# A change to a kernel

A Trainium2 kernel in raw Bass. Each change is traced through the code before it is run; then its result is given, and at the end why.

## The inputs

From the reference program:

~~~python
D_MODEL = 1024
BATCH = 1
SEQ = 256
DEPTH = 2
CTX_LEN = 256
GRID_W = 64
RET_HEADS = 4
RET_DK = 128
RET_DV = 128
RET_W = RET_HEADS * RET_DV
RET_CHUNK = 128
NA_HEADS = 8
NA_DH = 64
NA_W = NA_HEADS * NA_DH
NA_WIN_ROWS = 8
NA_WIN_COLS = 16
NA_ROW_BLOCK = 8
GQA_HEADS = 8
GQA_KV_HEADS = 2
GQA_DH = 64
GQA_W = GQA_HEADS * GQA_DH
GQA_KV_W = GQA_KV_HEADS * GQA_DH
Q_BLOCK = 128
ROPE_THETA = 10000.0
EPS = 1e-6
N_BRANCH = 3
IN_SPLITS = (RET_W, RET_W, RET_W, RET_W, NA_W, NA_W, NA_W, NA_W, GQA_W, GQA_KV_W, GQA_KV_W, GQA_W, N_BRANCH * D_MODEL)
IN_COLS = 4 * RET_W + 4 * NA_W + 2 * GQA_W + 2 * GQA_KV_W + N_BRANCH * D_MODEL
N_MIXERS = 2
N_A = (DEPTH + 1) // 2
N_B = DEPTH // 2
D_FF = 2816
LRU_WIDTH = D_MODEL
LRU_HEADS = 16
LRU_HEAD_DIM = LRU_WIDTH // LRU_HEADS
LRU_C = 8.0
CONV_WIDTH = 4
SG_WIDTH = D_MODEL
SG_HEADS = 8
SG_HEAD_DIM = SG_WIDTH // SG_HEADS
CHUNK = 128
NORM_EPS = 1e-6
_drawn_inputs = setup_inputs
def setup_inputs(seed=0):
    out = dict(first_inputs(seed))
    for name, value in second_inputs(seed + 1).items():
        if name != "x":
            out[name + "_2"] = value
    return out
def setup_inputs(seed=0):
    import zlib
    import numpy as np
    out = dict(_drawn_inputs(seed))
    spreads = {}
    factors = {'norm_w': 2.894,
     'ret_gn_w': 5.487,
     'na_rpb': 8.0,
     'q_norm_w': 8.0,
     'k_norm_w': 8.0,
     'rec_gate_a_b_2': 60.81,
     'rec_gate_x_b_2': 32.919,
     'sg_v_norm_2': 3.601}
    for name, (base, spread) in spreads.items():
        noise = np.random.default_rng([zlib.crc32(name.encode()), seed]).standard_normal(out[name].shape)
        drawn = base * np.exp(spread * noise) if base else spread * noise
        out[name] = jnp.asarray(drawn.astype(out[name].dtype))
    for name, factor in factors.items():
        out[name] = (out[name] * factor).astype(out[name].dtype)
    return out
~~~

## The kernel

This version passes the check below. Parts that the changes do not touch are left out, as marked.

~~~python
from contextlib import ExitStack
import numpy as np
import concourse.bass as bass
from concourse import mybir
F32 = mybir.dt.float32
F32R = mybir.dt.float32r
ALU = mybir.AluOpType
ACT = mybir.ActivationFunctionType
AX_X = mybir.AxisListType.X
P = 128
D = 1024
KC = D // P
SEQ = 256
BOTH = 2 * SEQ
DEPTH = 2
GRID_W = 64
# ... lines 17 to 20 left out
DH = 64
RPB_COLS = 31
D_FF = 2816
FC = D_FF // P
EPS = 1e-6
RAW = 6
SPLIT = 3
# ... lines 28 to 35 left out
    for layer in range(DEPTH):
        ada = [("ada", 0, n) for n in range(16, 24)] + [("ada", 1, n) for n in range(24)] if layer == 0 else []
# ... lines 38 to 55 left out
    for layer in range(DEPTH):
# ... lines 57 to 79 left out
        cols = slice(P * n, P * n + P)
        if kind == "ada":
            out[t] = column_tile(a["ada_w"][layer], cols)
        elif kind in ("gq", "gg"):
            out[t] = column_tile(a["w_in"][layer], IN_AT[kind] + GQA_COLS[n])
        elif kind in IN_AT:
# ... lines 86 to 88 left out
        elif kind in ("w_na_o", "w_ret_o"):
# ... lines 90 to 92 left out
        elif kind in ("ffn_g", "ffn_u"):
# ... lines 94 to 157 left out
def lay_out_bias(rpb):
    pad = np.pad(rpb, ((0, 0), (0, 0), (0, 0), (GRID_W - 16, GRID_W - 16)))
    shifted = np.stack([pad[..., GRID_W - 1 - q:2 * GRID_W - 1 - q] for q in range(GRID_W)], axis=3)
    by_row = np.stack([shifted[:, :, 5 - r:11 - r] for r in range(2)], axis=2)
# ... lines 162 to 174 stand in the diff
        self.dc, self.evac, self.f, self.first_half = dc, evac, f, first_half
        self.g, self.gate, self.h, self.half_n = g, gate, h, half_n
        self.hp, self.j, self.job, self.k = hp, j, job, k
        self.key_at, self.keys, self.layer, self.live = key_at, keys, layer, live
        self.m, self.m_n, self.mixer, self.norm = m, m_n, mixer, norm
        self.o_use, self.outs, self.part, self.s_use = o_use, outs, part, s_use
        self.slot, self.sq, self.src, self.t = slot, sq, src, t
        self.t_use, self.t_uses, self.tile, self.turn = t_use, t_uses, tile, turn
        self.u, self.up, self.what = u, up, what
class Schedule:
    def __init__(self):
        self.steps = []
        self.counts = {}
        self.uses = {}
        self.tile = 0
        self.half = 0
        self.background = []
        self.due = []
        self.bn = 0
    def count(self, kind):
        n = self.counts.get(kind, 0)
        self.counts[kind] = n + 1
        return n
    def use(self, bank):
        n = self.uses.get(bank, 0)
        self.uses[bank] = n + 1
        return n
    def add(self, kind, **fields):
        step = Step(kind=kind, n=self.count(kind), **fields)
        self.steps.append(step)
        return step
# ... lines 206 to 222 left out
    def product(self, what, src, n, blocks=KC, parts=(3, 3, 2), **fields):
        kind = TILES[self.tile][0]
        assert kind == what, (kind, what, self.tile)
        first_half = blocks < KC and self.half == 0
        job = Step(kind="job", n=self.use("G"), tile=self.tile, src=src, cols=n, blocks=blocks, what=what,
                   first_half=first_half, half_n=self.count("half") if first_half else None, **fields)
        base = 0 if blocks == KC else 4 * self.half
        if base == 0:
            self.split_ahead(self.tile)
        at = 0
# ... lines 233 to 242 left out
def schedule_layer(s, layer, h_norm):
    live = BOTH if layer == 0 else SEQ
    blocks = live // P
    groups = []
    first = {"h": h_norm}
    def src():
        return dict(src="h", norm=first.pop("h", None))
    def proj(what, n):
        return s.product(what, n=n, **src())
# ... lines 252 to 254 left out
        job = proj(name, BOTH)
# ... lines 256 to 263 left out
    def gate(name, g):
        job = proj(name, live)
        g.gate = s.add("gate", job=job, g=g, cols=live)
# ... lines 267 to 272 left out
        units = []
# ... lines 274 to 281 left out
        g.units = units
# ... lines 283 to 316 left out
        g.bias = s.add("bias", g=g)
# ... lines 318 to 323 left out
    ada = list(range(16, 24)) + [24 + n for n in range(24)] if layer == 0 else []
# ... lines 325 to 345 left out
        for dc in (2 * q, 2 * q + 1):
# ... lines 347 to 350 left out
        for i, dc in enumerate((2 * q, 2 * q + 1)):
# ... lines 352 to 363 left out
        job = proj(name, n)
# ... lines 365 to 392 left out
    norm = new_norm(s, live if layer == 0 else SEQ)
# ... lines 394 to 461 stand in the diff
    for n in range(KC):
        job = s.product("rec_y", n=SEQ, src="h", norm=None)
        s.add("rec_y", job=job, c=n)
        s.add("rec_decay", c=n)
    for n in range(KC):
        s.add("rec_root", c=n)
# ... lines 468 to 503 stand in the diff
    return (0 if i == 0 else 3 * i - 1) + (which == "u")
def block_kernel(nc, weights, params, consts, tokens, rpb, gate_a, gate_x, spatial, spatial_b, out):
# ... lines 506 to 508 left out
    with ctx:
        def sb(name, shape, dt=F32, stack=None):
            return (stack or ctx).enter_context(nc.sbuf_tensor(name, shape, dt))
        def sem(name):
            return ctx.enter_context(nc.semaphore(name))
# ... lines 514 to 517 left out
        h_hi = sb("h_hi", [P, KC, BOTH], F32R)
        h_lo = sb("h_lo", [P, KC, BOTH], F32R)
# ... lines 520 to 523 left out
        ada = sb("ada", [P, DEPTH, 24, 2])
        ada_a = sb("ada_a", [P, KC, 2])
        eps = sb("eps", [P, 1])
# ... lines 527 to 531 left out
        square = sb("square", [P, 2, BOTH])
        rstd = sb("rstd", [P, BOTH])
        scaled = sb("scaled", [P, 2, BOTH])
# ... lines 535 to 537 left out
        def C_(name):
            at = CONST_AT[name]
            return con[:, at:at + dict(CONSTS)[name]]
# ... lines 541 to 547 left out
        bias = hb("bias", [P, 2, 2, 6 * GRID_W])
# ... lines 549 to 574 left out
        mean_var = hb("mean_var", [P, 4, 2])
# ... lines 576 to 581 stand in the diff
        hid_lo = sb("hid_lo", [P, 2, SEQ], F32R)
# ... lines 583 to 585 left out
        rows_out = sb("rows_out", [P, 2, D])
        mixer = ExitStack()
        r_pad = sb("r_pad", [P, KC, SEQ + 3], stack=mixer)
# ... lines 589 to 591 left out
        y_act = sb("y_act", [P, KC, SEQ], stack=mixer)
# ... lines 593 to 595 left out
        sg_v = sb("sg_v", [P, KC, SEQ], stack=mixer)
        sg_u = sb("sg_u", [P, KC, SEQ], stack=mixer)
# ... lines 598 to 602 left out
        bank = [ctx.enter_context(nc.psum_tensor(f"bank{i}", [P, 512], F32)) for i in range(8)]
        G, S, T, O, M = bank[0:2], bank[2:4], bank[4:6], bank[6], bank[7]
# ... lines 605 to 607 left out
        tile_used = sem("tile_used")
        half_used = sem("half_used")
        g_free = [sem("g_free0"), sem("g_free1")]
        s_full, s_free = sem("s_full"), [sem("s_free0"), sem("s_free1")]
        t_full, t_free = sem("t_full"), [sem("t_free0"), sem("t_free1")]
        o_full, o_free = sem("o_full"), sem("o_free")
# ... lines 614 to 620 stand in the diff
        bias_landed, bias_ready = [sem("bias_landed0"), sem("bias_landed1")], sem("bias_ready")
        biased, max_ready, sum_ready = sem("biased"), sem("max_ready"), sem("sum_ready")
# ... lines 623 to 627 left out
        o_hi_ready, o_lo_ready = sem("o_hi_ready"), sem("o_lo_ready")
        head_rstd, qk_normed, cos_ready, rot_done = sem("head_rstd"), sem("qk_normed"), sem("cos_ready"), sem("rot_done")
# ... lines 630 to 635 stand in the diff
        ffn_added = sem("ffn_added")
        mix_zero, mix_landed = sem("mix_zero"), sem("mix_landed")
# ... lines 638 to 641 left out
        v_ready, v_normed, ws_cut = sem("v_ready"), sem("v_normed"), sem("ws_cut")
        mix_step = sem("mix_step")
        rows_stored = sem("rows_stored")
        def evacuated(job):
            return g_free[job.n % 2], job.n // 2 + 1
        def complete(job):
            return (half_used, job.half_n + 1) if job.first_half else (tile_used, job.tile + 1)
# ... lines 649 to 652 left out
        def residual_ready(up, k):
            if up.kind == "turn_in":
                return t_out(up.t_use)
            if up.kind in ("gated_residual", "plain_residual"):
# ... lines 657 to 663 stand in the diff
            if g.branch in ("gqa", "gqa_kv"):
# ... lines 665 to 668 left out
        def norm_weight(norm, k):
            name, row = norm.layer
            at = PARAM_AT[name] + KC * row + k
            return par[:, at:at + 1]
        def key_blocks(u):
            return range(u.key_at // P, u.key_at // P + u.keys // P)
        Q_SCALE = {"na": DH ** -0.5, "ret": 1.0}
        K_SCALE = {"na": 1.0, "ret": float(np.float32(P) ** np.float32(-0.5))}
        DECAY = 3 * P
        ffn_bank = [M, T[0], T[1], O]
        y_jobs = [st.job for st in steps if st.kind == "rec_y"]
        u_jobs = [st.job for st in steps if st.kind == "sg_u"]
# ... lines 681 to 702 left out
        def _(pool):
# ... lines 704 to 737 left out
            def merge_step(st):
# ... lines 739 to 742 left out
                pool.tensor_tensor(v, v, branch_sum[:, st.dc % 2, 0:st.cols], ALU.add).then_inc(added, 1)
            def spatial_weights_step(st):
# ... lines 745 to 751 stand in the diff
                if st.n == 0:
# ... lines 753 to 767 left out
            def rec_root_step(st):
                pool.wait_ge(root_out, st.n + 1)
# ... lines 770 to 776 stand in the diff
                if st.kind == "scores" and st.u.bias:
# ... lines 778 to 781 left out
        def _(act):
# ... lines 783 to 807 left out
            def turn_in_step(st):
                if st.k % 2:
                    return
                act.wait_ge(t_full, st.t_use + 1)
# ... lines 812 to 838 stand in the diff
                g, n = st.g, st.job.cols
                act.wait_ge(*complete(st.job))
                dst = g_buf(g, "q" if st.what == "query" else "k")
                scale = (Q_SCALE if st.what == "query" else K_SCALE)[g.branch]
# ... lines 843 to 906 left out
            def head_norm_step(st):
                n = st.cols
                act.wait_ge(m_full, st.m + 1)
                nc.scalar.activation(head_sq[:, 0:n], M[:, 0:n], ACT.Sqrt, bias=eps[:, 0:1]).then_inc(m_free, 1)
# ... lines 911 to 922 stand in the diff
                    nc.scalar.activation(hid_hi[:, i % 2, :], hidden[:, i % 2, :], ACT.Copy).then_inc(hid_hi_ready, 1)
                def round_(i, r=None):
# ... lines 925 to 928 left out
                    silu(i + 1, r)
# ... lines 930 to 935 stand in the diff
                peeled = 2 if t0 + 3 * FC == NT else 0
# ... lines 937 to 944 left out
            def rec_gates_step(st):
# ... lines 946 to 948 left out
                nc.scalar.activation(g_a[:, st.c, :], b[:, 0:SEQ], ACT.Sigmoid, bias=par[:, at_a:at_a + 1])\
# ... lines 950 to 963 stand in the diff
                scale = lam[:, 0, st.c:st.c + 1]
                nc.scalar.activation(th[:, st.c, :], g_a[:, st.c, :], ACT.Tanh, scale=scale).then_inc(decays, 1)
# ... lines 966 to 974 left out
            def mix_split(c, n):
# ... lines 976 to 992 stand in the diff
                    .then_inc(t_free[st.t_use % 2], 1)
            def sg_mix_step(st):
                mix_split(st.c, KC + st.n)
            run = {"split": split_step, "turn_in": turn_in_step, "square": square_step, "rms": rms_step,
                   "normed": normed_step, "evacuate": evacuate_step, "value_rows": value_rows_step,
# ... lines 998 to 1004 stand in the diff
                if st.kind in run:
                    run[st.kind](st)
        @block.vector
        def _(dve):
# ... lines 1009 to 1046 left out
            def ada_scale_step(st):
                at = PARAM_AT["norm_w"] + KC * st.layer
                dve.wait_ge(*evacuated(last_ada[st.layer]))
                for j in range(2):
# ... lines 1051 to 1059 stand in the diff
                    dve.wait_ge(rstd_ready, norm.n + 1)
                if st.h is not None and k >= 2:
                    dve.wait_ge(h_lo_ready, st.h - 1)
                if norm.how == "ada":
                    if k == 0:
                        dve.wait_ge(a_ready, 2 * norm.layer + 2)
                    for j in range(2):
                        at = slice(SEQ * j, SEQ * j + SEQ)
                        ins = dve.scalar_tensor_tensor(out=scaled[:, k % 2, at], in0=x[:, k, at],
# ... lines 1069 to 1092 stand in the diff
                if k == KC - 1:
                    h_low(st, c)
# ... lines 1095 to 1207 left out
            def rotate_step(st):
# ... lines 1209 to 1218 left out
                dve.wait_ge(cos_ready, st.n + 1)
                dve.wait_ge(m_free, st.m + 1)
# ... lines 1221 to 1229 stand in the diff
                    dve.tensor_tensor(hidden[:, i % 2, :], silu_g[:, i % 2, :], S[i % 2][:, 0:SEQ], ALU.mult)\
                        .then_inc(hid_ready, 1)
# ... lines 1232 to 1236 left out
                def round_(i, r=None):
                    a = t0 + 2 + 3 * i
# ... lines 1239 to 1249 stand in the diff
                with dve.Fori(0, (FC - 2 - peeled) // 2) as r:
                    round_(1, r)
                    round_(2, r)
                for i in range(FC - 1 - peeled, FC - 1):
                    round_(i)
# ... lines 1255 to 1268 stand in the diff
                w = [par[:, at + KC * i:at + KC * i + 1] for i in range(4)]
# ... lines 1270 to 1275 stand in the diff
                dve.tensor_scalar(dst, r_pad[:, c, 0:SEQ], w[0], par[:, b:b + 1], ALU.mult, ALU.add)\
                    .then_inc(conv_step, 1)
# ... lines 1278 to 1318 left out
            def sg_mix_step(st):
# ... lines 1320 to 1325 left out
                q = mix_t[:, c % 2, :].rearrange("p (t d) -> p t d", t=2)
                s = S[st.s_use % 2][:, 0:SEQ].rearrange("p (t d) -> p t d", t=2)
# ... lines 1328 to 1340 stand in the diff
                   "conv": conv_step_dve, "rec_decay": rec_decay_step, "rec_scan": rec_scan_step,
# ... lines 1342 to 1346 left out
        def _(pe):
# ... lines 1348 to 1397 left out
            def turn_in_step(st):
                pe.wait_ge(con_landed, 16)
                pe.wait_ge(tok_landed, 32)
                if st.t_use >= 2:
                    pe.wait_ge(t_free[st.t_use % 2], st.t_use // 2)
# ... lines 1403 to 1417 stand in the diff
                pe.wait_ge(f_ready, st.f + 1)
                pe.wait_ge(t_free[st.t_use % 2], st.t_use // 2)
# ... lines 1420 to 1504 left out
            def ffn_step(st):
                f, t0, norm = st.n, st.t, st.norm
                def up(i, which, r=None, first=False):
                    t = t0 + ffn_tile(which, i)
# ... lines 1509 to 1515 stand in the diff
                            pe.wait_ge(h_lo_ready, norm.chunks[k].h + 1)
                        ins = three(dst, (t % SPLIT, k), h_hi[:, k, 0:SEQ], h_lo[:, k, 0:SEQ], k == 0, k == KC - 1)
# ... lines 1518 to 1530 left out
                def round_(i, r=None):
                    up(i + 1, "g", r)
# ... lines 1533 to 1538 stand in the diff
                    round_(1, r)
                    round_(2, r)
                down(FC - 1, last=True)
            def rec_gates_step(st):
# ... lines 1543 to 1548 left out
                nc.tensor.matmul(s[:, SEQ:BOTH], gate_w[:, 1, st.c, :], r_conv[:, st.c, :], start=True, stop=True)\
                    .then_inc(s_full, 1)
            def spatial_weights_step(st):
                pe.wait_ge(ws_cut, 1)
                for i in range(2):
                    u = st.t_uses[i]
                    pe.wait_ge(t_free[u % 2], u // 2)
                    for h in range(4):
                        ins = nc.tensor.transpose(T[u % 2][:, P * h:P * h + P], ws[:, 4 * i + h, :], ident)
# ... lines 1558 to 1565 left out
            def sg_mix_step(st):
                pe.wait_ge(*t_out(st.turn.t_use))
                pe.wait_ge(s_free[st.s_use % 2], st.s_use // 2)
                for b in range(2):
# ... lines 1570 to 1576 stand in the diff
                   "rotate": rotate_step, "ffn": ffn_step, "rec_gates": rec_gates_step,
# ... lines 1578 to 1581 left out
def kernel(**inputs):
# ... lines 1583 to 1598 left out
    args = [nc.dram_tensor(f"in_{n}", v.shape, F32, kind="ExternalInput").ap() for n, v in arrays.items()]
    args.append(nc.dram_tensor("out", (SEQ, D), F32, kind="ExternalOutput").ap())
# ... lines 1601 to 1603 left out
~~~

## The check

Each version is built for the chip and then run in the instruction-level simulator with its race detector on. The run must end, and the outputs must be finite and agree with the reference within bounds. A version can fail by a data race, a semaphore race, a deadlock, NaN or inf, wrong values, a read of memory that it has not written, or a refusal by the build. The simulator fills memory that was never written with NaN and refuses most reads of bytes that still belong to an earlier tile. The race detector takes semaphore waits and drains, with what follows from them, as order. Queue order serves between TensorE's matmuls and transposes, except in the row-tile case below; on another engine it does not order a compute instruction's write after an earlier compute instruction's read, whatever the distance. It also counts as data races, when nothing orders them, two engines on one PSUM bank and 32-partition quadrant, reads included; two matmuls from different row tiles of one tiling mode into one bank and quadrant; and two Pool instructions in which different Q7 cores both read or both write the same 16 partitions, the cores being counted from each operand's start partition. A wait on an engine's compute instruction covers its earlier compute instructions. Most reads of SBUF or PSUM bytes last written under another tensor's name are refused, padding included.

## Change 1, to the kernel above

~~~diff
--- before.py
+++ after.py
@@ -162,13 +162,14 @@
     by_row = by_row.reshape(DEPTH, NA_HEADS // 2, 2, 2, 6, GRID_W, GRID_W)
     return by_row.transpose(0, 1, 3, 5, 2, 4, 6).reshape(DEPTH, NA_HEADS // 2, P, 2, 6 * GRID_W)
 class Step:
-    def __init__(self, kind, n, add_n=None, at=None, b=None, base=None, before=None, bias=None, blocks=None,
+    def __init__(self, kind, n, chunks=None, first=None, last=None, units=None, how=None, up_n=None, add_n=None, at=None, b=None, base=None, before=None, bias=None, blocks=None,
                  bn_at=None, br=None, branch=None, c=None, cols=None, dc=None, evac=None, f=None,
                  first_half=None, g=None, gate=None, h=None, half_n=None, hp=None, j=None, job=None, k=None,
                  key_at=None, keys=None, layer=None, live=None, m=None, m_n=None, mixer=None, norm=None,
                  o_use=None, outs=None, part=None, s_use=None, slot=None, sq=None, src=None, t=None,
                  t_use=None, t_uses=None, tile=None, turn=None, u=None, up=None, what=None):
         self.kind, self.n = kind, n
+        self.chunks, self.first, self.last, self.units, self.how, self.up_n = chunks, first, last, units, how, up_n
         self.add_n, self.at, self.b, self.base = add_n, at, b, base
         self.before, self.bias, self.blocks, self.bn_at = before, bias, blocks, bn_at
         self.br, self.branch, self.c, self.cols = br, branch, c, cols
@@ -394,68 +395,77 @@
     for dc in range(KC):
         job = s.product("w_out", n=live, src="m", norm=None)
         up = s.add("gated_residual", job=job, dc=dc, layer=layer, cols=live)
-        s.add("square", norm=norm, k=dc, up=up, sq=s.count("sq"))
-        if dc >= 1:
-            s.add("square_sum", norm=norm, k=dc - 1)
-    s.add("square_sum", norm=norm, k=KC - 1)
+        square(s, norm, dc, 1, up)
     if layer == 0:
         norm.cols = BOTH
     return norm
-def new_norm(s, cols):
-    norm = Step(kind="norm", n=s.count("norm"), cols=cols, m=s.use("M"))
-    return norm
-def finish_norm(s, norm, how, layer=None):
-    norm.how, norm.layer = how, layer
-    s.add("rms", norm=norm)
-    split = how in ("ada", "h")
-    norm.chunks = [s.add("normed", norm=norm, k=k, f=s.count("f") if split or how == "out" else None,
-                         h=s.count("h") if split else None, t_use=s.use("T") if how == "out" else None)
-                   for k in range(KC)]
-    return norm
-def squares(s, norm, ups):
-    for k in range(KC):
-        s.add("square", norm=norm, k=k, up=ups[k], sq=s.count("sq"))
-        if k >= 1:
-            s.add("square_sum", norm=norm, k=k - 1)
-    s.add("square_sum", norm=norm, k=KC - 1)
+def new_norm(s, cols, how=None, weight=None):
+    return Step("norm", s.count("norm"), cols=cols, m=s.use("M"), how=how, layer=weight, units=[], chunks=[])
+def square(s, norm, k, chunks, up):
+    st = s.add("square", norm=norm, k=k, blocks=chunks, up=up, first=not norm.units,
+               add_n=s.count("sq_add") if norm.units else None)
+    norm.units.append(st)
+def follow(s, norm, q, ups):
+    if norm.how == "h":
+        for k in (2 * q, 2 * q + 1):
+            norm.chunks.append(s.add("split_x", norm=norm, k=k, up=ups[k], h=s.count("h")))
+    square(s, norm, 2 * q, 2, ups[2 * q + 1])
+def normed(s, norm, k):
+    split = norm.how == "ada"
+    st = s.add("normed", norm=norm, k=k, f=s.count("f") if split or norm.how == "out" else None,
+               h=s.count("h") if split else None, t_use=s.use("T") if norm.how == "out" else None)
+    norm.chunks.append(st)
+    return st
 def build_schedule():
     s = Schedule()
     for t in range(AHEAD):
         s.add("split", t=t)
-    ups = [s.add("turn_in", k=k, t_use=s.use("T")) for k in range(KC)]
     norm = new_norm(s, BOTH)
-    squares(s, norm, ups)
+    for k in range(KC):
+        square(s, norm, k, 1, s.add("turn_in", k=k, t_use=s.use("T")))
+    s.add("rms", norm=norm)
     for n in range(16):
         job = s.product("ada", n=2, src="c", norm=None, parts=(8,))
         s.add("ada", job=job, at=n)
     for layer in range(DEPTH):
+        if layer:
+            s.add("rms", norm=norm)
+        norm.how, norm.layer = "ada", layer
         s.add("ada_scale", layer=layer)
-        finish_norm(s, norm, "ada", layer)
+        for k in range(KC):
+            normed(s, norm, k)
         norm = schedule_layer(s, layer, norm)
-    ups = finish_norm(s, norm, "residual", ("final_norm_w", 0)).chunks
+    norm.how, norm.layer = "residual", ("final_norm_w", 0)
+    s.add("rms", norm=norm)
+    before, norm = norm, new_norm(s, SEQ, "h", ("ffn1_norm", 0))
+    for q in range(KC // 2):
+        ups = [normed(s, before, k) for k in (2 * q, 2 * q + 1)]
+        follow(s, norm, q, [None] * (2 * q) + ups)
     for layer in range(DEPTH):
-        for f in (0, 1):
-            norm = new_norm(s, SEQ)
-            squares(s, norm, ups)
-            finish_norm(s, norm, "h", (f"ffn{f + 1}_norm", layer))
-            ffn = s.add("ffn", t=s.tile, norm=norm)
-            s.tile += 3 * FC
-            ups = [ffn] * KC
-            if f == 0:
-                norm = new_norm(s, SEQ)
-                squares(s, norm, ups)
-                finish_norm(s, norm, "h", ("mix_norm", layer))
-                ups = (schedule_recurrent if layer == 0 else schedule_spatial)(s, norm)
-    norm = new_norm(s, SEQ)
-    squares(s, norm, ups)
-    finish_norm(s, norm, "out", ("final_norm", 0))
+        norm = schedule_ffn(s, norm, "h", ("mix_norm", layer))
+        mixer = schedule_recurrent if layer == 0 else schedule_spatial
+        norm = mixer(s, norm, ("ffn2_norm", layer))
+        norm = schedule_ffn(s, norm, *((("h", ("ffn1_norm", 1))) if layer == 0 else ("out", ("final_norm", 0))))
+    s.add("rms", norm=norm)
+    for k in range(KC):
+        normed(s, norm, k)
     s.add("store")
     assert s.tile == NT
     return s
-def schedule_recurrent(s, norm):
+def schedule_ffn(s, norm, how, weight):
+    ffn = s.add("ffn", t=s.tile, norm=norm)
+    s.tile += 3 * FC
+    after = new_norm(s, SEQ, how, weight)
+    for q in range(KC // 2):
+        up = s.add("ffn_residual", u=ffn, k=q)
+        follow(s, after, q, [up] * KC)
+    return after
+def schedule_recurrent(s, norm, weight):
     for n in range(KC):
         job = s.product("rec_r", n=SEQ, src="h", norm=norm if n == 0 else None)
-        s.add("conv", job=job, c=n)
+        if n == 0:
+            s.add("rms", norm=norm)
+        s.add("conv", job=job, c=n, norm=norm)
         if n >= 1:
             s.add("rec_gates", c=n - 1, s_use=s.use("S"))
     s.add("rec_gates", c=KC - 1, s_use=s.use("S"))
@@ -468,36 +478,37 @@
         s.add("rec_scan", c=n)
     for n in range(KC):
         s.add("rec_out", c=n)
-    return mixer_out(s, "rec_o", 0)
-def schedule_spatial(s, norm):
+    return mixer_out(s, "rec_o", 0, weight)
+def schedule_spatial(s, norm, weight):
     def mix(c):
         turn = s.add("sg_turn", c=c, t_use=s.use("T"))
         s.add("sg_mix", c=c, turn=turn, s_use=s.use("S"))
     s.add("spatial_weights", t_uses=[s.use("T"), s.use("T")])
-    vnorm = new_norm(s, SEQ)
+    vnorm = new_norm(s, SEQ, "v", ("sg_v_norm", 0))
     for n in range(KC):
         job = s.product("sg_v", n=SEQ, src="h", norm=norm if n == 0 else None)
-        s.add("sg_v", job=job, c=n, norm=vnorm, sq=s.count("sq"))
-        if n >= 1:
-            s.add("square_sum", norm=vnorm, k=n - 1)
-    s.add("square_sum", norm=vnorm, k=KC - 1)
-    vnorm.how, vnorm.layer = "v", ("sg_v_norm", 0)
-    s.add("rms", norm=vnorm)
-    vnorm.chunks = []
+        if n == 0:
+            s.add("rms", norm=norm)
+        square(s, vnorm, n, 1, s.add("sg_v", job=job, c=n, norm=norm))
     for n in range(KC):
         job = s.product("sg_u", n=SEQ, src="h", norm=None)
+        if n == 0:
+            s.add("rms", norm=vnorm)
         s.add("sg_u", job=job, c=n)
-        vnorm.chunks.append(s.add("normed", norm=vnorm, k=n, h=None))
+        normed(s, vnorm, n)
         if n >= 1:
             mix(n - 1)
     mix(KC - 1)
-    return mixer_out(s, "sg_o", 1)
-def mixer_out(s, what, mixer):
+    return mixer_out(s, "sg_o", 1, weight)
+def mixer_out(s, what, mixer, weight):
+    norm = new_norm(s, SEQ, "h", weight)
     ups = []
     for n in range(KC):
         job = s.product(what, n=SEQ, src="mix", norm=None, mixer=mixer)
         ups.append(s.add("plain_residual", job=job, dc=n))
-    return ups
+        if n % 2:
+            follow(s, norm, n // 2, ups)
+    return norm
 def ffn_tile(which, i):
     if which == "o":
         return 3 * i + 4 if i < FC - 1 else 3 * FC - 1
@@ -576,6 +587,7 @@
         ret_rs = hb("ret_rs", [P, 4])
         hybrid.close()
         branch_sum = square
+        sum_sq = scaled[:, 0, :]
         silu_g = sb("silu_g", [P, 2, SEQ])
         hidden = sb("hidden", [P, 2, SEQ])
         hid_hi = sb("hid_hi", [P, 2, SEQ], F32R)
@@ -614,7 +626,7 @@
         m_full, m_free = sem("m_full"), sem("m_free")
         par_landed, con_landed, tok_landed = sem("par_landed"), sem("con_landed"), sem("tok_landed")
         set_up_dve, set_up_act, set_up_pool = sem("set_up_dve"), sem("set_up_act"), sem("set_up_pool")
-        squared, sq_used = sem("squared"), sem("sq_used")
+        squared, sq_added = sem("squared"), sem("sq_added")
         rstd_ready = sem("rstd_ready")
         f_ready, shifted, h_hi_ready, h_lo_ready = sem("f_ready"), sem("shifted"), sem("h_hi_ready"), sem("h_lo_ready")
         renormed, ada_half, a_ready = sem("renormed"), sem("ada_half"), sem("a_ready")
@@ -630,6 +642,8 @@
         added = sem("added")
         m_hi_ready, m_lo_ready = sem("m_hi_ready"), sem("m_lo_ready")
         residual_half = sem("residual_half")
+        gate_scaled, silu_scaled = sem("gate_scaled"), sem("silu_scaled")
+        v_rows, u_ready = sem("v_rows"), sem("u_ready")
         silu_ready, hid_ready, hid_hi_ready, hid_lo_ready = (
             sem("silu_ready"), sem("hid_ready"), sem("hid_hi_ready"), sem("hid_lo_ready"))
         ffn_out = sem("ffn_out")
@@ -657,7 +671,14 @@
                 return evacuated(up.job)
             if up.kind == "normed":
                 return renormed, k + 1
-            return ffn_added, 4 * up.n + k // 2 + 1
+            if up.kind == "sg_v":
+                return v_rows, up.c + 1
+            return ffn_added, up.n + 1
+        def square_of(st):
+            n = st.blocks * st.norm.cols
+            return sum_sq[:, 0:n] if st.first else square[:, st.add_n % 2, 0:n]
+        def rstd_of(norm):
+            return scaled[:, 1, 0:SEQ] if norm.how == "v" else rstd[:, 0:norm.cols]
         def g_buf(g, which):
             if which == "q":
                 return q_s[:, g.slot, :]
@@ -745,7 +766,29 @@
                 pool.wait_ge(mix_landed, 6 * 16)
                 pool.affine_select(out=ws[:, :, :], in_=ws[:, :, :], compare_op=ALU.is_ge, fill=0.0, base=0,
                                    pattern=[[0, KC], [-1, P]], channel_multiplier=1).then_inc(ws_cut, 1)
+            def square_step(st):
+                if st.first:
+                    return
+                pool.wait_ge(squared, st.n + 1)
+                n = st.blocks * st.norm.cols
+                if st.add_n:
+                    pool.wait_ge(sq_added, st.add_n)
+                pool.tensor_tensor(sum_sq[:, 0:n], sum_sq[:, 0:n], square_of(st), ALU.add).then_inc(sq_added, 1)
             def ffn_step(st):
+                mixer_parameters(st)
+                f = st.n
+                pool.wait_ge(rstd_ready, st.norm.n + 1)
+                def scale_silu(i, r=None):
+                    cnt = 0 if r is None else r * 2
+                    pool.wait_ge(silu_ready, cnt + (FC * f + i + 1))
+                    v = silu_g[:, i % 2, :]
+                    pool.tensor_tensor(v, v, rstd[:, 0:SEQ], ALU.mult).then_inc(silu_scaled, 1)
+                scale_silu(0)
+                scale_silu(1)
+                with pool.Fori(0, (FC - 2) // 2) as r:
+                    scale_silu(2, r)
+                    scale_silu(3, r)
+            def mixer_parameters(st):
                 if st.n % 2:
                     return
                 pool.wait_ge(h_lo_ready, st.norm.chunks[KC - 1].h + 1)
@@ -770,7 +813,7 @@
                 pool.wait_ge(gated_ready, st.n + 1)
                 v = g_x[:, st.c, :]
                 pool.tensor_tensor(v, v, th[:, st.c, :], ALU.mult).then_inc(bx_ready, 1)
-            run = {"bias": bias_step, "decay": decay_step, "ret_out": ret_out_step,
+            run = {"square": square_step, "bias": bias_step, "decay": decay_step, "ret_out": ret_out_step,
                    "rotate": rotate_step, "merge": merge_step, "spatial_weights": spatial_weights_step,
                    "ffn": ffn_step, "rec_gates": rec_gates_step, "rec_root": rec_root_step}
             for st in steps:
@@ -812,27 +855,29 @@
                 nc.scalar.activation(x[:, st.k, :], T[st.t_use % 2][:, :], ACT.Copy).then_inc(t_free[st.t_use % 2], 1)
             def square_step(st):
                 act.wait_ge(*residual_ready(st.up, st.k))
-                if st.k >= 2:
-                    act.wait_ge(sq_used, (KC - 1) * st.norm.n + st.k - 1)
-                c = st.norm.cols
-                nc.scalar.activation(square[:, st.k % 2, 0:c], x[:, st.k, 0:c], ACT.Square).then_inc(squared, 1)
+                if st.add_n is not None and st.add_n >= 2:
+                    act.wait_ge(sq_added, st.add_n - 1)
+                c, n = st.norm.cols, st.blocks
+                src = sg_v[:, st.k:st.k + n, :] if st.norm.how == "v" else x[:, st.k:st.k + n, 0:c]
+                nc.scalar.activation(square_of(st).rearrange("p (a b) -> p a b", a=n), src, ACT.Square)\
+                    .then_inc(squared, 1)
             def rms_step(st):
-                c = st.norm.cols
-                act.wait_ge(m_full, st.norm.m + 1)
-                nc.scalar.activation(rstd[:, 0:c], M[:, 0:c], ACT.Sqrt, bias=eps[:, 0:1]).then_inc(m_free, 1)
+                norm = st.norm
+                act.wait_ge(m_full, norm.m + 1)
+                nc.scalar.activation(rstd_of(norm), M[:, 0:norm.cols], ACT.Sqrt, bias=eps[:, 0:1]).then_inc(m_free, 1)
+            def split_x_step(st):
+                act.wait_ge(*residual_ready(st.up, st.k))
+                nc.scalar.activation(h_hi[:, st.k, 0:SEQ], x[:, st.k, 0:SEQ], ACT.Copy, scale=norm_weight(st.norm, st.k))\
+                    .then_inc(h_hi_ready, 1)
             def normed_step(st):
                 norm, k = st.norm, st.k
-                if norm.how == "ada":
-                    act.wait_ge(f_ready, st.f + 1)
-                    for j in range(2):
-                        v = scaled[:, k % 2, SEQ * j:SEQ * j + SEQ]
-                        nc.scalar.activation(v, v, ACT.Identity, bias=ada[:, norm.layer, k, j:j + 1])\
-                            .then_inc(shifted, 1)
-                    act.wait_ge(shifted, 2 * (KC * norm.layer + k + 1))
-                elif norm.how == "h":
-                    act.wait_ge(f_ready, st.f + 1)
-                else:
+                if norm.how != "ada":
                     return
+                act.wait_ge(f_ready, st.f + 1)
+                for j in range(2):
+                    v = scaled[:, k % 2, SEQ * j:SEQ * j + SEQ]
+                    nc.scalar.activation(v, v, ACT.Identity, bias=ada[:, norm.layer, k, j:j + 1]).then_inc(shifted, 1)
+                act.wait_ge(shifted, 2 * (KC * norm.layer + k + 1))
                 nc.scalar.activation(h_hi[:, k, 0:norm.cols], scaled[:, k % 2, 0:norm.cols], ACT.Copy)\
                     .then_inc(h_hi_ready, 1)
             def evacuate_step(st):
@@ -911,12 +956,9 @@
             def ffn_step(st):
                 f, t0 = st.n, st.t
                 def silu(i, r=None):
-                    up = 0 if r is None else r * 6
                     cnt = 0 if r is None else r * 2
-                    act.wait_ge(tile_used, up + (t0 + ffn_tile("g", i) + 1))
-                    if i >= 2:
-                        act.wait_ge(hid_ready, cnt + (FC * f + i - 1))
-                    nc.scalar.activation(silu_g[:, i % 2, :], G[i % 2][:, 0:SEQ], ACT.Silu).then_inc(silu_ready, 1)
+                    act.wait_ge(gate_scaled, cnt + (FC * f + i + 1))
+                    nc.scalar.activation(silu_g[:, i % 2, :], silu_g[:, i % 2, :], ACT.Silu).then_inc(silu_ready, 1)
                 def hid(i, r=None):
                     cnt = 0 if r is None else r * 2
                     act.wait_ge(hid_ready, cnt + (FC * f + i + 1))
@@ -930,6 +972,7 @@
                     if r is not None or a + 4 < NT:
                         split(a + 4, r)
                 split(t0 + 2, None)
+                rms_step(st)
                 split(t0 + 3, None)
                 silu(0)
                 round_(0)
@@ -950,14 +993,6 @@
                     .then_inc(gates_ready, 1)
                 nc.scalar.activation(g_x[:, st.c, :], b[:, SEQ:BOTH], ACT.Sigmoid, bias=par[:, at_x:at_x + 1])\
                     .then_inc(s_free[st.s_use % 2], 1)
-            def conv_step_act(st):
-                act.wait_ge(*complete(st.job))
-                nc.scalar.activation(r_pad[:, st.c, 3:], G[st.job.n % 2][:, 0:SEQ], ACT.Copy)\
-                    .then_inc(g_free[st.job.n % 2], 1)
-            def rec_y_step(st):
-                act.wait_ge(*complete(st.job))
-                nc.scalar.activation(y_act[:, st.c, :], G[st.job.n % 2][:, 0:SEQ], ACT.Copy)\
-                    .then_inc(g_free[st.job.n % 2], 1)
             def rec_decay_step(st):
                 act.wait_ge(gates_ready, st.c + 1)
                 act.wait_ge(set_up_dve, 10)
@@ -976,17 +1011,13 @@
                 act.wait_ge(mix_ready, n + 1)
                 nc.scalar.activation(mix_hi[:, c, :], mix_t[:, n % 2, :], ACT.Copy).then_inc(mix_hi_ready, 1)
             def sg_v_step(st):
-                act.wait_ge(*complete(st.job))
-                nc.scalar.activation(sg_v[:, st.c, :], G[st.job.n % 2][:, 0:SEQ], ACT.Gelu_apprx_tanh)\
-                    .then_inc(g_free[st.job.n % 2], 1)
                 act.wait_ge(*evacuated(st.job))
-                if st.c >= 2:
-                    act.wait_ge(sq_used, (KC - 1) * st.norm.n + st.c - 1)
-                nc.scalar.activation(square[:, st.c % 2, 0:SEQ], sg_v[:, st.c, :], ACT.Square).then_inc(squared, 1)
+                v = sg_v[:, st.c, :]
+                nc.scalar.activation(v, v, ACT.Gelu_apprx_tanh).then_inc(v_rows, 1)
             def sg_u_step(st):
-                act.wait_ge(*complete(st.job))
-                nc.scalar.activation(sg_u[:, st.c, :], G[st.job.n % 2][:, 0:SEQ], ACT.Gelu_apprx_tanh)\
-                    .then_inc(g_free[st.job.n % 2], 1)
+                act.wait_ge(*evacuated(st.job))
+                v = sg_u[:, st.c, :]
+                nc.scalar.activation(v, v, ACT.Gelu_apprx_tanh).then_inc(u_ready, 1)
             def sg_turn_step(st):
                 act.wait_ge(t_full, st.t_use + 1)
                 nc.scalar.activation(sg_vt[:, st.c % 2, :], T[st.t_use % 2][:, 0:SEQ], ACT.Copy)\
@@ -998,7 +1029,7 @@
                    "gate": gate_step, "merge_gate": merge_gate_step, "merge": merge_step, "scores": scores_step,
                    "turn_probs": turn_probs_step, "turn_out": turn_out_step, "decay": decay_step,
                    "head_evacuate": head_evacuate_step, "head_norm": head_norm_step, "ffn": ffn_step,
-                   "rec_gates": rec_gates_step, "conv": conv_step_act, "rec_y": rec_y_step, "rec_decay": rec_decay_step, "rec_root": rec_root_step,
+                   "rec_gates": rec_gates_step, "split_x": split_x_step, "rec_decay": rec_decay_step, "rec_root": rec_root_step,
                    "rec_out": rec_out_step, "sg_v": sg_v_step, "sg_u": sg_u_step, "sg_turn": sg_turn_step,
                    "sg_mix": sg_mix_step}
             for st in steps:
@@ -1051,9 +1082,28 @@
                     dve.scalar_tensor_tensor(out=ada_a[:, :, j], in0=ada[:, st.layer, KC:2 * KC, j], scalar=1.0,
                                              in1=par[:, at:at + KC], op0=ALU.add, op1=ALU.mult).then_inc(a_ready, 1)
             def rms_step(st):
-                c = st.norm.cols
-                dve.wait_ge(m_free, st.norm.m + 1)
-                dve.reciprocal(rstd[:, 0:c], rstd[:, 0:c]).then_inc(rstd_ready, 1)
+                norm = st.norm
+                dve.wait_ge(m_free, norm.m + 1)
+                dve.reciprocal(rstd_of(norm), rstd_of(norm)).then_inc(rstd_ready, 1)
+            def split_x_step(st):
+                k = st.k
+                dve.wait_ge(*residual_ready(st.up, k))
+                dve.wait_ge(h_hi_ready, st.h + 1)
+                dve.scalar_tensor_tensor(out=h_lo[:, k, 0:SEQ], in0=x[:, k, 0:SEQ], scalar=norm_weight(st.norm, k),
+                                         in1=h_hi[:, k, 0:SEQ].bitcast(F32), op0=ALU.mult, op1=ALU.subtract)\
+                    .then_inc(h_lo_ready, 1)
+            def scaled_product(st, dst, norm=None):
+                if norm is not None:
+                    dve.wait_ge(rstd_ready, norm.n + 1)
+                dve.wait_ge(*complete(st.job))
+                dve.tensor_tensor(dst, G[st.job.n % 2][:, 0:SEQ], rstd[:, 0:SEQ], ALU.mult)\
+                    .then_inc(g_free[st.job.n % 2], 1)
+            def rec_y_step(st):
+                scaled_product(st, y_act[:, st.c, :])
+            def sg_v_step(st):
+                scaled_product(st, sg_v[:, st.c, :], st.norm)
+            def sg_u_step(st):
+                scaled_product(st, sg_u[:, st.c, :])
             def normed_step(st):
                 norm, k, c = st.norm, st.k, st.norm.cols
                 if k == 0:
@@ -1069,24 +1119,23 @@
                                                        scalar=ada_a[:, k, j:j + 1], in1=rstd[:, at],
                                                        op0=ALU.mult, op1=ALU.mult)
                     ins.then_inc(f_ready, 1)
-                elif norm.how in ("h", "out"):
-                    if norm.how == "out" and k >= 2:
+                elif norm.how == "out":
+                    if k >= 2:
                         dve.wait_ge(t_full, st.t_use - 1)
                     dve.scalar_tensor_tensor(out=scaled[:, k % 2, 0:c], in0=x[:, k, 0:c], scalar=norm_weight(norm, k),
                                              in1=rstd[:, 0:c], op0=ALU.mult, op1=ALU.mult).then_inc(f_ready, 1)
-                    if norm.how == "out":
-                        dve.wait_ge(t_full, st.t_use + 1)
-                        dve.tensor_copy(rows_out[:, :, P * k:P * k + P],
-                                        T[st.t_use % 2][:, 0:SEQ].rearrange("p (t d) -> p t d", t=2))\
-                            .then_inc(t_free[st.t_use % 2], 1)
-                        return
+                    dve.wait_ge(t_full, st.t_use + 1)
+                    dve.tensor_copy(rows_out[:, :, P * k:P * k + P],
+                                    T[st.t_use % 2][:, 0:SEQ].rearrange("p (t d) -> p t d", t=2))\
+                        .then_inc(t_free[st.t_use % 2], 1)
+                    return
                 elif norm.how == "residual":
                     dve.scalar_tensor_tensor(out=x[:, k, 0:SEQ], in0=x[:, k, 0:SEQ], scalar=norm_weight(norm, k),
                                              in1=rstd[:, 0:SEQ], op0=ALU.mult, op1=ALU.mult).then_inc(renormed, 1)
                     return
                 else:
                     dve.scalar_tensor_tensor(out=sg_v[:, k, :], in0=sg_v[:, k, :], scalar=norm_weight(norm, k),
-                                             in1=rstd[:, 0:SEQ], op0=ALU.mult, op1=ALU.mult).then_inc(v_normed, 1)
+                                             in1=rstd_of(norm), op0=ALU.mult, op1=ALU.mult).then_inc(v_normed, 1)
                     return
                 if k >= 1:
                     h_low(norm.chunks[k - 1], c)
@@ -1221,9 +1270,16 @@
                 dve.tensor_tensor(dst[:, 0:SEQ], head_rows[:, st.n % 2, 0:SEQ], head_sq[:, 0:SEQ], ALU.add).then_inc(rot_done, 1)
             def ffn_step(st):
                 f, t0 = st.n, st.t
+                def gate(i, r=None):
+                    cnt, up = (0, 0) if r is None else (r * 2, r * 6)
+                    dve.wait_ge(tile_used, up + (t0 + ffn_tile("g", i) + 1))
+                    if i >= 2:
+                        dve.wait_ge(hid_ready, cnt + (FC * f + i - 1))
+                    dve.tensor_tensor(silu_g[:, i % 2, :], G[i % 2][:, 0:SEQ], rstd[:, 0:SEQ], ALU.mult)\
+                        .then_inc(gate_scaled, 1)
                 def mult(i, r=None):
                     cnt, up = (0, 0) if r is None else (r * 2, r * 6)
-                    dve.wait_ge(silu_ready, cnt + (FC * f + i + 1))
+                    dve.wait_ge(silu_scaled, cnt + (FC * f + i + 1))
                     dve.wait_ge(tile_used, up + (t0 + ffn_tile("u", i) + 1))
                     if i >= 2:
                         dve.wait_ge(hid_lo_ready, cnt + (FC * f + i - 1))
@@ -1239,11 +1295,15 @@
                     split(a + 2, r)
                     low(i, r)
                     split(a + 3, r)
+                    gate(i + 1, r)
                     if r is not None or a + 4 < NT:
                         split(a + 4, r)
                     mult(i + 1, r)
                 split(t0 + 2)
+                rms_step(st)
                 split(t0 + 3)
+                dve.wait_ge(rstd_ready, st.norm.n + 1)
+                gate(0)
                 mult(0)
                 round_(0)
                 peeled = 2 if t0 + 3 * FC == NT else 0
@@ -1255,14 +1315,15 @@
                 low(FC - 1)
                 if t0 + 3 * FC - 1 + AHEAD < NT:
                     split(t0 + 3 * FC - 1 + AHEAD)
-                for q in range(4):
-                    if q < 3:
-                        dve.wait_ge(ffn_out, 3 * f + q + 1)
-                    else:
-                        dve.wait_ge(tile_used, t0 + 3 * FC)
-                    v = x[:, 2 * q:2 * q + 2, 0:SEQ]
-                    dve.scalar_tensor_tensor(out=v, in0=ffn_bank[q][:, :].rearrange("p (c t) -> p c t", c=2),
-                                             scalar=0.5, in1=v, op0=ALU.mult, op1=ALU.add).then_inc(ffn_added, 1)
+            def ffn_residual_step(st):
+                q, ffn = st.k, st.u
+                if q < 3:
+                    dve.wait_ge(ffn_out, 3 * ffn.n + q + 1)
+                else:
+                    dve.wait_ge(tile_used, ffn.t + 3 * FC)
+                v = x[:, 2 * q:2 * q + 2, 0:SEQ]
+                dve.scalar_tensor_tensor(out=v, in0=ffn_bank[q][:, :].rearrange("p (c t) -> p c t", c=2),
+                                         scalar=0.5, in1=v, op0=ALU.mult, op1=ALU.add).then_inc(ffn_added, 1)
             def conv_step_dve(st):
                 c = st.c
                 at = PARAM_AT["rec_conv_w"] + c
@@ -1270,6 +1331,7 @@
                 b = PARAM_AT["rec_conv_b"] + c
                 if c == 0:
                     dve.memset(r_pad[:, :, 0:3], 0.0).then_inc(mix_step, 1)
+                scaled_product(st, r_pad[:, c, 3:], st.norm)
                 dve.wait_ge(*evacuated(st.job))
                 dve.wait_ge(mix_step, 1)
                 dst = r_conv[:, c, :]
@@ -1328,13 +1390,14 @@
                 dve.tensor_tensor(q, s, ws_b[:, c, :].unsqueeze(1).to_broadcast([P, 2, P]), ALU.add)\
                     .then_inc(s_free[st.s_use % 2], 1)
                 dve.wait_ge(*s_out(st.s_use))
-                dve.wait_ge(*evacuated(u_jobs[c]))
+                dve.wait_ge(u_ready, c + 1)
                 dve.tensor_tensor(mix_t[:, c % 2, :], mix_t[:, c % 2, :], sg_u[:, c, :], ALU.mult)\
                     .then_inc(mix_ready, 1)
                 mix_low(c, KC + st.n)
             run = {"split": lambda st: split(st.t), "turn_in": turn_in_step, "ada": ada_step,
                    "ada_scale": ada_scale_step, "rms": rms_step, "normed": normed_step, "value_turn": value_turn_step,
-                   "gate": gate_step, "merge": merge_step, "gated_residual": gated_residual_step,
+                   "split_x": split_x_step, "rec_y": rec_y_step, "sg_v": sg_v_step, "sg_u": sg_u_step,
+                   "ffn_residual": ffn_residual_step, "gate": gate_step, "merge": merge_step, "gated_residual": gated_residual_step,
                    "plain_residual": plain_residual_step, "scores": scores_step, "turn_probs": turn_probs_step,
                    "values": values_step, "turn_out": turn_out_step, "ret_scores": ret_scores_step,
                    "ret_out": ret_out_step, "head_norm": head_norm_step, "rotate": rotate_step, "ffn": ffn_step,
@@ -1403,15 +1466,16 @@
                 for b in range(4):
                     ins = nc.tensor.transpose(T[st.t_use % 2][:, P * b:P * b + P], tok[:, b, P * st.k:P * st.k + P], ident)
                 ins.then_inc(t_full, 1)
-            def square_sum_step(st):
+            def rms_step(st):
                 norm = st.norm
-                c = norm.cols
-                pe.wait_ge(squared, st.n + 1)
-                if st.k == 0 and norm.m:
+                c, units = norm.cols, norm.units
+                pe.wait_ge(sq_added, units[-1].add_n + 1)
+                if norm.m:
                     pe.wait_ge(m_free, norm.m)
-                ins = nc.tensor.matmul(M[:, 0:c], C_("mean_all"), square[:, st.k % 2, 0:c], start=(st.k == 0),
-                                       stop=(st.k == KC - 1))
-                ins.then_inc(m_full if st.k == KC - 1 else sq_used, 1)
+                for j in range(units[0].blocks):
+                    ins = nc.tensor.matmul(M[:, 0:c], C_("mean_all"), sum_sq[:, c * j:c * j + c], start=(j == 0),
+                                           stop=(j == units[0].blocks - 1))
+                ins.then_inc(m_full, 1)
             def normed_step(st):
                 if st.norm.how != "out":
                     return
@@ -1509,7 +1573,7 @@
                     base, cnt = (0, 0) if r is None else (r * 6, r * 2)
                     pe.wait_ge(lo_ready, base + (t + 1))
                     if i >= 2:
-                        pe.wait_ge(silu_ready if which == "g" else hid_ready, cnt + (FC * f + i - 1))
+                        pe.wait_ge(gate_scaled if which == "g" else hid_ready, cnt + (FC * f + i - 1))
                     dst = (G if which == "g" else S)[i % 2][:, 0:SEQ]
                     for k in range(KC):
                         if first:
@@ -1533,6 +1597,7 @@
                     up(i + 1, "u", r)
                     down(i, r)
                 up(0, "g", first=True)
+                rms_step(st)
                 up(0, "u")
                 round_(0)
                 with pe.Fori(0, (FC - 2) // 2) as r:
@@ -1570,7 +1635,7 @@
                     ins = nc.tensor.matmul(S[st.s_use % 2][:, P * b:P * b + P], sg_vt[:, st.c % 2, P * b:P * b + P],
                                            ws_t[:, st.c, :], start=True, stop=True)
                 ins.then_inc(s_full, 1)
-            run = {"product": product_step, "turn_in": turn_in_step, "square_sum": square_sum_step,
+            run = {"product": product_step, "turn_in": turn_in_step, "rms": rms_step,
                    "normed": normed_step, "value_turn": value_turn_step, "scores": scores_step,
                    "turn_probs": turn_probs_step, "values": values_step, "turn_out": turn_out_step,
                    "ret_scores": ret_scores_step, "ret_out": ret_out_step, "head_norm": head_norm_step,
~~~

### Trace

1. Hunks in diff order.
- `Step` gains the fields `chunks`, `units`, `how`, `first` and others.
- The schedule replaces `square_sum` by `square` units summed into `sum_sq`. `follow` adds `split_x` right after each pair of residuals. `rms` for an "h" norm moves behind the first product.
- `sum_sq = scaled[:, 0, :]`. New semaphores are `sq_added`, `gate_scaled`, `silu_scaled`, `v_rows`, `u_ready`.
- `residual_ready`, `square_of`, `rstd_of` change. The v norm keeps its rstd in `scaled[:, 1]`.
- Pool adds squares and scales `silu_g` by rstd.
- ACT: `square`, `rms`, `split_x`, in-place Silu and Gelu.
- DVE: `split_x`, `scaled_product`, `gate` reading G, and `ffn_residual` as its own step.
- PE: one `rms` step on bank M, also called inside `ffn_step`. `up` waits on `gate_scaled`.

2. Are the squares sound? Take add_n 0, 1, 2. ACT writes `square[:, add_n % 2]`. For add_n = 2 it waits `sq_added` >= 1, which is add 0, the last reader of slot 0. Pool waits `squared` >= st.n+1, and `squared` rises once per unit, the first included. It also waits `sq_added` >= add_n for its own read of `sum_sq`. PE waits `units[-1].add_n + 1`. Sizes are 1x512, 1x256 or 2x256, all within 512. This closes.

3. Does a two-chunk square read x too early after the residual norm? `residual_ready` gives `renormed, k + 1` with k = 2q, one short of chunk 2q+1. ACT has run `split_x` for 2q+1 first, waiting `renormed` >= 2q+2. For `plain_residual`, the two `split_x` waits cover both G parities. For ffn, `ffn_added, up.n + 1` covers the pair. Closed by `act.wait_ge(*residual_ready(st.up, st.k))` in `split_x_step`.

4. Can `sum_sq` collide with other uses of `scaled`? A "normed" step of kind ada or out writes `scaled[:, 0]` after `rstd_ready`, which follows `m_free`, `m_full` and so PE's read. The v norm's first square follows `v_rows`, then `g_free`, then `rstd_ready` of the mix norm. That too is behind PE's previous read. Closed.

5. Counts of norms: n = 0 input, 1 and 2 from the layers, 3 ffn1, 4 mix, 5 ffn2, 6 ffn1, 7 mix, 8 v, 9 ffn2, 10 out. The `rms` steps come in that same order, so `norm.n + 1` on `rstd_ready` matches, and the M indices rise likewise.

6. FFN arithmetic: gate = G * rstd, then Silu, then Pool multiplies by rstd, then DVE multiplies by S. This is silu(r g) * r u, as needed once h no longer holds rstd. Handshake: `gate(i)` for i >= 2 waits `hid_ready` >= FC f+i-1, which is mult(i-2). ACT waits `gate_scaled` >= FC f+i+1. Pool takes i = 0, 1, then pairs 2..21 in 10 trips. DVE waits `silu_scaled`. PE `up(i,"g")` for i >= 2 waits `gate_scaled` >= FC f+i-1, which is gate(i-2), the last reader of G[i%2]. No cycle shows at i = 0, 2 or 21. DVE issues gate(i+1) before mult(i+1), and neither needs down(i+1).

7. Bank M inside ffn: PE `rms_step` writes M, ACT reads it, then down(0) writes M as `ffn_bank[0]`. down(0) needs hidden chunk 0, which comes from mult(0), Pool's scaling, `rstd_ready` and `m_free`. The part of `down` left out cannot form hidden chunk 0 sooner. Closed by Pool's `pool.wait_ge(rstd_ready, st.norm.n + 1)`.

8. T banks after an ffn: `ffn_residual` q = 1, 2 reads T[0], T[1] without touching `t_free`. Can `spatial_weights` on PE overwrite them? PE waits `ws_cut`. Pool increments that after its queue has passed the adds of the preceding norm. The last add waits for the last square, which waits for all of `ffn_added`. Closed.

9. G at the start of an ffn. `up` has these waits: `pe.wait_ge(lo_ready, base + (t + 1))`, then only if i >= 2 a wait on `gate_scaled` (for "g", else on `hid_ready`), and with `first` a per-chunk `pe.wait_ge(h_lo_ready, norm.chunks[k].h + 1)`. None is on `g_free`. In the old schedule every chunk's h_lo came after rstd, hence after all eight residuals. What is chunk 0 behind now?

10. Trace ffn f = 1, after `mixer_out(s, "rec_o", 0, weight)`. DVE order is residual 0, residual 1, split_x 0, split_x 1, residual 2, ..., residual 6, residual 7, split_x 6, split_x 7. So `h_lo_ready` reaches `chunks[0].h + 1` after split_x 0, with residuals 2 to 7 still ahead. PE enters `up(0, "g", first=True)` after issuing rec_o jobs 6 and 7, which occupy the two G banks, one each. One of them is G[0], whichever the parity.

11. Could `lo_ready` >= t0+1 cover it? AHEAD is 2: round FC-2 splits up to t0+3FC, and the closing line splits `t0 + 3 * FC - 1 + AHEAD` next. `split_ahead` of job 6 (tile t0-2) therefore yields the split of tile t0, placed before residual 6 on DVE. The wait ends after residual 5 at most. PE order from jobs 6 and 7 likewise gives only residuals up to 5 if each waits its bank's previous evacuation. The product's own wait is in lines left out, but a job 7 wait for residual 7 is impossible and for residual 6 would concern the other bank.

12. The k = 0 matmul with `start` writes G[0][:, 0:SEQ] while DVE's `plain_residual` of job 6 or 7 still has to read that bank. For job 7 in G[0], DVE cannot even begin until job 7 completes, and PE goes straight on. For job 6, nothing printed orders its read against the write either. The later wait for chunk 7's h_lo would order it, but comes at k = 7, after seven chunks of writes. The Trainium skill's PSUM page says TensorE write and VectorE read of one bank and quadrant at once is a collision and that the hardware does not arbitrate.

13. Is the first ffn (f = 0) affected? Its chunk 0 follows residual-norm `rstd_ready`, behind all gated residuals: safe. f = 2 follows an ffn whose last `gate` read precedes down(21): safe. f = 3, after sg_o, repeats the fault of f = 1. `rec_r` job 0 after ffn 0 finds G read out through hid_lo_ready: safe.

14. Legality of the remaining new operands: Pool touches only SBUF (`silu_g`, `rstd`, `square`, `scaled`). The DVE products take one PSUM input each. The ACT `split_x` scale is a [P, 1] column. `h_lo` is formed from x times the same weight, minus `h_hi`. No refusal is seen.

15. Weighing: the unordered pair on G[0] at f = 1 holds on every schedule, because no wait links it. A stall or earlier fault was not found. The forecast is a data race between PE's first gate matmul of the second ffn and DVE's last residual reads of bank G[0].

Verdict before the run: it fails with a data race (chance of passing: 6 in 100).

### Result

The version failed with a data race.

~~~text
PsumBankConflict: PSUM bank conflict (core 0): PE WRITE(bank0) and the earlier DVE READ(bank0) both use PSUM bank 0, partitions 0-31, and nothing orders them: the earlier instruction is DVE instruction #1340 and engine PE is only synchronized with DVE instructions through #1339.
Prior Instruction I-6118 : DVE TensorTensor wait:S[tile_used]>=309 out=[dt.float32@x_set+3072:[[4096, 128], [1, 256]]] in=[dt.float32@bank0_set:[[512, 128], [1, 256]], dt.float32@x_set+3072:[[4096, 128], [1, 256]]] op=AluOpType.add  update:S[g_free0]++1
Current Instruction I-15325 :  PE Matmult wait:S[h_lo_ready]>=33 out=[dt.float32@bank0_set:[[512, 128], [1, 256]]] in=[dt.float32r@h_hi_set:[[4096, 128], [1, 256]], dt.float32r@w_hi_set+1024:[[3072, 128], [1, 128]]] start_tensor_calc=True stop_tensor_calc=False tile_size=(128, 128) tile_position=(0, 0) 
~~~

## Trying a fix

Steps 9 to 12 found it. DVE #1340 is `plain_residual` of job 6 (tile 308, `x` offset 3072, chunk 6) reading G[0]; PE's `h_lo_ready` >= 33 is chunk 0 of ffn f = 1. A wait on G[0]'s evacuations is needed, and serves f = 3 too.

~~~diff
--- before.py
+++ after.py
@@ -454,5 +454,5 @@
     return s
 def schedule_ffn(s, norm, how, weight):
-    ffn = s.add("ffn", t=s.tile, norm=norm)
+    ffn = s.add("ffn", t=s.tile, norm=norm, base=(s.uses["G"] + 1) // 2)
     s.tile += 3 * FC
     after = new_norm(s, SEQ, how, weight)
@@ -1597,4 +1597,5 @@
                     up(i + 1, "u", r)
                     down(i, r)
+                pe.wait_ge(g_free[0], st.base)
                 up(0, "g", first=True)
                 rms_step(st)
~~~

With N jobs scheduled, (N + 1) // 2 of them lie in G[0], so the wait ends exactly after the last one's evacuation. That evacuation needs only PE work already issued, so no cycle arises. G[1] is first written after chunk 7's h_lo, behind residual 7. The count adds no increment. What remains is a second fault in the many reordered steps that this race hid, above all in the left-out lines. Chance of passing: 77 in 100.

The patched version passed the check.

The run confirms that waiting for G[0]'s last evacuation closes the race, f = 3 included; it was not run on a chip. This cures the fault: the gate matmuls of chunks 0 to 5 give up only their overlap with residual 6 and may still overlap residual 7, which reads G[1]. The two hunks work as one and were tested together.

## Why change 1 failed

The check decides the case: two engines on one PSUM bank and quadrant need order. The Trainium skill's PSUM page says that the hardware does not arbitrate such a collision and that colliding reads return wrong data. Before the change, h_lo came after rstd and so after all eight residuals, which protected G[0]. A chip is exposed whenever timing lets the two meet or the write land first; not run.

The trace in hindsight. The forecast before the run was right, and steps 9 to 12 decided it.

Step 12 has false words. It says the ordering wait "comes at k = 7, after seven chunks of writes". `split_x` 6 already follows residuals 6 and 7 on DVE, so the wait at k = 6 orders the read, after six chunks (0 to 5).

The result settles which job holds G[0]: job 6. It also agrees with step 11's bound at the split before residual 6, which rested partly on product lines left out.

The second site in step 13, f = 3 after sg_o, was not reached by the failing run. The patched version covers it through the same wait.

Step 8's T-bank closure follows from the printed Pool and ACT waits, and the patched version passed without another wait there.

To carry over. When a change lets the first operand chunk of a phase become ready before the earlier phase's last PSUM evacuations, check that the first matmul into each reused bank is ordered after that bank's own release, since the late operand wait may have been its only protection.
